# A change to a kernel

A Trainium2 kernel in Tile. Each change is traced through the code before it is run; then its result is given, and at the end why.

## The inputs

From the reference program:

~~~python
D_MODEL = 1024
BATCH = 1
SEQ = 1024
DEPTH = 2
DEC_BATCH = 1
DEC_SEQ = 32
PAST_LEN = 256
CHUNK = 64
N_A = DEPTH // 2
N_B = DEPTH - N_A
POOL_WINDOWS = (2, 4, 8, 16)
POOL_GROUP = D_MODEL // 8
POOL_WIDTH = 4 * POOL_GROUP
POOL_HIST = max(POOL_WINDOWS) - 1
N_DIFF_HEADS = 4
DIFF_HEAD_DIM = D_MODEL // 16
DIFF_V_DIM = 2 * DIFF_HEAD_DIM
DIFF_Q_WIDTH = N_DIFF_HEADS * 2 * DIFF_HEAD_DIM
DIFF_OUT_WIDTH = N_DIFF_HEADS * DIFF_V_DIM
N_MEM = 256
N_MEM_HEADS = 4
MEM_HEAD_DIM = D_MODEL // 8
MEM_WIDTH = N_MEM_HEADS * MEM_HEAD_DIM
MIX_IN = POOL_WIDTH + MEM_WIDTH
MIX_OUT = POOL_WIDTH + MEM_WIDTH
D_FF = 4 * D_MODEL
Q_BLOCK = 128
EPS = 1e-6
kernel_name = "yoco_pool_diffattn_streaming_step"
_drawn_inputs = setup_inputs
def setup_inputs(seed: int = 0) -> dict:
    key = jax.random.key(seed)
    ks = iter(jax.random.split(key, 32))
    f32 = jnp.float32
    nrm = lambda shape, s=1.0: jax.random.normal(next(ks), shape, f32) * s
    gain = lambda shape: 1.0 + 0.05 * jax.random.normal(next(ks), shape, f32)
    return {
        "x_prompt": nrm((BATCH, SEQ, D_MODEL)),
        "x_sample": nrm((DEC_BATCH, DEC_SEQ, D_MODEL)),
        "mem_prompt": nrm((BATCH, N_MEM, D_MODEL)),
        "cache_k": nrm((DEC_BATCH, PAST_LEN, N_DIFF_HEADS, DIFF_V_DIM)),
        "cache_v": nrm((DEC_BATCH, PAST_LEN, N_DIFF_HEADS, DIFF_V_DIM)),
        "cache_mem_k": nrm((DEPTH, DEC_BATCH, N_MEM, N_MEM_HEADS, MEM_HEAD_DIM)),
        "cache_mem_v": nrm((DEPTH, DEC_BATCH, N_MEM, N_MEM_HEADS, MEM_HEAD_DIM)),
        "state_pool": nrm((N_A, DEC_BATCH, POOL_HIST, POOL_WIDTH)),
        "g_attn": gain((DEPTH, D_MODEL)),
        "w_in": nrm((DEPTH, D_MODEL, MIX_IN), D_MODEL ** -0.5),
        "w_out": nrm((DEPTH, MIX_OUT, D_MODEL), MIX_OUT ** -0.5),
        "g_mem": gain((DEPTH, D_MODEL)),
        "w_mem_kv": nrm((DEPTH, D_MODEL, 2 * MEM_WIDTH), D_MODEL ** -0.5),
        "g_ffn": gain((DEPTH, D_MODEL)),
        "w_ff1": nrm((DEPTH, D_MODEL, D_FF), D_MODEL ** -0.5),
        "w_ff2": nrm((DEPTH, D_FF, D_MODEL), D_FF ** -0.5),
        "w_pool": nrm((N_A, 4, POOL_GROUP, POOL_GROUP), POOL_GROUP ** -0.5),
        "pool_scale": gain((N_A, POOL_WIDTH)),
        "lambda_qk": nrm((N_B, 4, DIFF_HEAD_DIM), 0.1),
        "g_subln": gain((N_B, DIFF_V_DIM)),
        "g_kv": gain((D_MODEL,)),
        "w_kv": nrm((D_MODEL, 2 * N_DIFF_HEADS * DIFF_V_DIM), D_MODEL ** -0.5),
        "g_final": gain((D_MODEL,)),
    }
def setup_inputs(seed=0):
    import zlib
    import numpy as np
    out = dict(_drawn_inputs(seed))
    spreads = {}
    factors = {'g_subln': 4.257}
    for name, (base, spread) in spreads.items():
        noise = np.random.default_rng([zlib.crc32(name.encode()), seed]).standard_normal(out[name].shape)
        drawn = base * np.exp(spread * noise) if base else spread * noise
        out[name] = __import__('jax').numpy.asarray(drawn.astype(out[name].dtype))
    for name, factor in factors.items():
        out[name] = (out[name] * factor).astype(out[name].dtype)
    return out
~~~

## The kernel

This version passes the check below. Parts that the changes do not touch are left out, as marked.

~~~python
import math
from contextlib import ExitStack
import numpy as np
import concourse.bass as bass
import concourse.tile as tile
from concourse import mybir
F32 = mybir.dt.float32
F32R = mybir.dt.float32r
AF = mybir.ActivationFunctionType
ALU = mybir.AluOpType
AX = mybir.AxisListType
D = 1024
SEQ = 1024
NS = 32
NT = SEQ + NS
GW = 352
NG = 3
C = 8
PAST = 256
EPS = 1e-6
LAM_INIT = 0.8 - 0.6 * math.exp(-0.3)
SLOPES = [2.0 ** (-2 * (h + 1)) for h in range(4)]
SC_MEM = 128.0 ** -0.5
SC_DIFF = 64.0 ** -0.5
NB = 16
NW = 8
NRAW = 6
NWB = 14
STEPS = 44
LAG = 22
ORDER = (2, 0, 1)
YOFF = 896
GA, GM, GF, GKV, GFIN, PSC, GSUB = 0, 16, 32, 48, 56, 64, 68
class Kern:
    def __init__(self, ctx, tc, t):
        self.ctx, self.tc, self.nc, self.t = ctx, tc, tc.nc, t
    def mm3(self, ps, ah, al, bh, bl, first, last, more=False):
        mm = self.nc.tensor.matmul
        mm(ps, lhsT=ah, rhs=bh, start=first, stop=False, skip_group_check=more)
        mm(ps, lhsT=ah, rhs=bl, start=False, stop=False, skip_group_check=more)
        mm(ps, lhsT=al, rhs=bh, start=False, stop=last, skip_group_check=more)
    def split(self, hi, lo, src, lo_eng=None):
        self.nc.scalar.copy(hi, src)
        (lo_eng or self.nc.vector).tensor_tensor(lo, src, hi.bitcast(F32), ALU.subtract)
# ... lines 45 to 69 left out
    def raw_tile(self, src):
        raw = self.wpool.tile([128, 4, 128], F32, tag="wraw", name="wraw", bufs=NRAW)
        self.nc.sync.dma_start(raw.rearrange("p a b -> p (a b)"), src)
        return raw
    def weight_load(self):
        if self.wstop:
            return
        w = next(self.wlist, None)
        if w is None:
            self.wstop = True
        else:
            self.wraw.append(([self.raw_tile(w[0][:, 512 * a:512 * a + 512]) for a in range(2)],) + w[1:])
    def part(self, src, eng):
        pool, n = self.wdest
        hi = pool.tile([128, 4, 128], F32R, tag="whi", name="whi", bufs=n)
        lo = pool.tile([128, 4, 128], F32R, tag="wlo", name="wlo", bufs=n)
        self.nc.scalar.copy(hi, src)
        eng.tensor_tensor(lo, src, hi.bitcast(F32), ALU.subtract)
        return hi, lo
    def weight_split(self):
        nc = self.nc
        if not self.wraw:
            self.weight_load()
        if not self.wraw:
            return
        raws, gcol, eng = self.wraw.pop(0)
        if gcol is not None:
            for a, raw in enumerate(raws):
                g = self.gains[:, gcol + 4 * a:gcol + 4 * a + 4].unsqueeze(2).broadcast_to([128, 4, 128])
                nc.gpsimd.tensor_tensor(raw, raw, g, ALU.mult)
        self.wready.append([self.part(raw, eng) for raw in raws])
    def weight(self):
        while len(self.wready) < 1 + self.ahead:
            n = len(self.wready)
            self.weight_split()
            if len(self.wready) == n:
                break
        return self.wready.pop(0)
    def dense(self, ps, W, g):
        for _ in self.g_dense(ps, W, g):
            pass
    def g_dense(self, ps, W, g, chunks=range(C)):
        for c in chunks:
            hi, lo = W[c // 4]
            self.mm3(ps, hi[:, c % 4, :], lo[:, c % 4, :], self.xh[g][:, c, :], self.xl[g][:, c, :],
                     c == 0, c == C - 1)
            yield 0.45
        if chunks[-1] == C - 1:
            self.tick()
    def stile(self):
        return self.xtile() if self.xbanks else self.sctile()[:, :512]
    def xtile(self):
        return self.psum.tile([128, 512], F32, tag="xb", name="xb", bufs=4)
    def banks(self, name, xbanks):
        self.xbanks = xbanks
        return self.tc.tile_pool(name=name, bufs=1, space=bass.MemoryType.PSUM, reuse_waits="tile")
    def mmtile(self):
        return self.psum.tile([128, 512], F32, tag="mm", name="mm", bufs=2)
    def dntile(self):
        return self.psum.tile([128, 512], F32, tag="dn", name="dn", bufs=2)
    def sctile(self):
        return self.psum.tile([128, 1024], F32, tag="sc", name="sc", bufs=2)
    def alloc_x(self, g):
        h = self.xpool.tile([128, C, GW], F32R, tag=f"xh{g}", name=f"xh{g}")
        l = self.xpool.tile([128, C, GW], F32R, tag=f"xl{g}", name=f"xl{g}")
        self.xh[g], self.xl[g] = h, l
    def after(self, tiles, fn):
        self.pend.append([tiles, fn])
    def tick(self):
        due = [x for x in self.pend if x[0] <= 1]
        self.pend = [[n - 1, fn] for n, fn in self.pend if n > 1]
        for _, fn in due:
            fn()
    def sumsq_add(self, acc, x, first, pool, N=GW, tag="sq", eng=None):
        nc = self.nc
        if first:
            nc.scalar.activation(acc, x, AF.Square)
            return
        sq = pool.tile([128, N], F32, tag=tag, name="sq", bufs=2)
        nc.scalar.activation(sq, x, AF.Square)
        (eng or nc.vector).tensor_tensor(acc, acc, sq, ALU.add)
    def rstd(self, acc, n, r, pool=None, tile=None, out=False):
        nc = self.nc
        N = r.shape[-1]
        ps = (tile or self.stile)()[:, :N]
# ... lines 155 to 157 left out
        y = (pool or self.base).tile([128, N], F32, tag="rs_y", name="rs_y", bufs=1)
        nc.scalar.activation(y, ps, AF.Ln, bias=self.epsc, scale=1.0 / n)
# ... lines 160 to 165 left out
    def new_rs(self, g):
        self.rs[g] = self.xpool.tile([128, GW], F32, tag=f"rs{g}", name=f"rs{g}")
        return self.rs[g]
    def take(self, x, g, c, gcol=None, pool=(1, 3, 5)):
        h, lo = self.xh[g][:, c, :], self.xl[g][:, c, :]
        if gcol is None:
            self.split(h, lo, x, self.nc.gpsimd if c in pool else self.nc.vector)
            return
        gain = self.gains[:, gcol + c:gcol + c + 1]
        self.nc.scalar.mul(h, x, gain)
        self.nc.vector.scalar_tensor_tensor(lo, x, gain, h.bitcast(F32), ALU.mult, ALU.subtract)
    def setup(self):
        nc, t, ctx, tc = self.nc, self.t, self.ctx, self.tc
        self.done = set()
        self.pu, self.pend, self.last_exp, self.last_add = {}, [], None, None
        self.wlist, self.wraw, self.wready, self.ahead, self.wstop = self.weights(), [], [], 1, False
        self.base = ctx.enter_context(tc.tile_pool(name="base", bufs=1))
        self.dram = ctx.enter_context(tc.tile_pool(name="dram", bufs=1, space=bass.MemoryType.DRAM))
        nc.scalar.preload_act_table_set("natural_log_exp_and_others")
        self.wpool = ctx.enter_context(tc.tile_pool(name="wpool", bufs=1))
        self.wdest = self.wpool, NW
        self.xpool = ctx.enter_context(tc.tile_pool(name="xpool", bufs=1))
        self.xh, self.xl, self.rs = [None] * NG, [None] * NG, [None] * NG
        b = self.base
        self.gains = b.tile([128, 69], F32, name="gains")
        nc.sync.dma_start(self.gains, t["gains"])
        self.ones = b.tile([128, 128], F32, name="ones")
        nc.vector.memset(self.ones, 1.0)
        self.epsc = b.tile([128, 1], F32, name="epsc")
        nc.vector.memset(self.epsc, EPS)
        self.kscr = [[self.dram.tile([128, 256], F32, name=f"kscr{l}{h}") for h in range(4)] for l in range(2)]
        self.vscr = [[self.dram.tile([128, 2, 128], F32, name=f"vscr{l}{h}") for h in range(4)] for l in range(2)]
        self.oscr = [[self.dram.tile([128, NT], F32, name=f"oscr{l}{c}") for c in range(8)] for l in range(2)]
        self.xscr = [self.dram.tile([128, C, GW], F32, name=f"xscr{g}") for g in range(NG)]
    def setup_late(self, b):
        nc, t = self.nc, self.t
        self.dtab = b.tile([128, 1152], F32R, name="dtab")
        self.slid = b.tile([128, 4, 128], F32R, name="slid")
        self.dists = b.tile([128, 288], F32, name="dists")
        self.claim(b, (("os", 512, 2),))
        nc.sync.dma_start(self.dists, t["dists"])
        for i in range(0, 1152, 384):
            dt = b.tile([128, 384], F32, tag="os", name="dt", bufs=2)
# ... lines 209 to 212 left out
        lq = b.tile([128, 388], F32, tag="os", name="lq", bufs=2)
# ... lines 214 to 221 left out
        self.lam = b.tile([128, 1], F32, name="lam")
        nc.vector.tensor_scalar(self.lam, ex[:, 0:1], ex[:, 1:2], LAM_INIT, ALU.subtract, ALU.add)
        self.gsub = b.tile([128, 1], F32, name="gsub")
        nc.vector.tensor_scalar(self.gsub, self.gains[:, GSUB:GSUB + 1], 1.0 - LAM_INIT, None, ALU.mult)
    def mem_load(self, p):
        self.mx = p.tile([128, C, 256], F32, name="memx", tag="memx")
        self.nc.sync.dma_start(self.mx, self.t["mem"])
    def mem_rstd(self, p):
        self.mr = p.tile([128, 256], F32, tag="mr", name="mr")
        acc = p.tile([128, 256], F32, tag="mks", name="macc", bufs=2)
        for c in range(C):
            self.sumsq_add(acc, self.mx[:, c, :], c == 0, p, 256, "mvs", self.nc.gpsimd)
        self.rstd(acc, D, self.mr)
    def mem_gain(self, l, p):
        for _ in self.mem_gains(l, p):
            pass
    def mem_gains(self, l, p):
        nc = self.nc
        self.mh = p.tile([128, C, 256], F32R, tag="mh", name="mh")
        self.ml = p.tile([128, C, 256], F32R, tag="ml", name="ml")
        for c in range(C):
            k = GM + 8 * l + c
            g = self.gains[:, k:k + 1]
            nc.scalar.mul(self.mh[:, c, :], self.mx[:, c, :], g)
            nc.vector.scalar_tensor_tensor(self.ml[:, c, :], self.mx[:, c, :], g, self.mh[:, c, :].bitcast(F32),
                                           ALU.mult, ALU.subtract)
            yield
    def mem_parts(self, p):
        yield from self.mem_gains(0, p)
        self.mem_rstd(p)
    def mem_kv(self, l, j, p):
        nc, t = self.nc, self.t
        W = self.weight()
        ps = self.dntile()[:, :256]
# ... lines 256 to 260 left out
        s = p.tile([128, 256], F32, tag="mks", name="mks", bufs=2)
# ... lines 262 to 267 left out
    def mem_v(self, l, j, s, p):
        nc, t = self.nc, self.t
        pt = self.dntile()[:, :256]
        for a in range(2):
            nc.tensor.transpose(pt[:, 128 * a:128 * a + 128], s[:, 128 * a:128 * a + 128], self.ident)
        s2 = p.tile([128, 2, 128], F32, tag="mvs", name="mvs", bufs=2)
        nc.scalar.copy(s2.rearrange("p a b -> p (a b)"), pt)
        nc.sync.dma_start(t["mem_v"][l, j - 4], s2)
        nc.sync.dma_start(self.vscr[l][j - 4], s2)
    def mem_project(self, l, h, p, out, qs, gate=()):
        nc = self.nc
        W = self.weight()
        for key in gate:
            yield from self.until(key)
        q = [self.qp.tile([128, 2, 512], F32R, tag="q", name="mq", bufs=self.nq) for a in range(2)]
        for g in range(NG):
            ps = self.dntile()[:, :GW]
            yield from self.g_dense(ps, W, g)
            qf = p.tile([128, GW], F32, tag="qf", name="qf", bufs=2)
            nc.vector.tensor_tensor(qf, ps, self.rs[g], ALU.mult)
# ... lines 288 to 295 left out
    def mem_load_kv(self, l, h, p):
        nc, t = self.nc, self.t
        kr = p.tile([128, 256], F32, tag="mkr", name="mkr", bufs=1)
        nc.sync.dma_start(kr, self.kscr[l][h])
        k = p.tile([128, 2, 256], F32R, tag="mk", name="mk", bufs=self.nmk)
        v = p.tile([128, 2, 2, 128], F32R, tag="mv", name="mv", bufs=self.nmk)
        self.split(k[:, 0], k[:, 1], kr)
        vr = p.tile([128, 2, 128], F32, tag="mkr", name="mvr", bufs=1)
        nc.sync.dma_start(vr, self.vscr[l][h])
        self.split(v[:, 0], v[:, 1], vr)
        return k, v
    def mem_scores(self, p, kv, q, key):
# ... lines 308 to 310 left out
        for i in range(4):
            qc = slice(128 * i, 128 * i + 128)
            self.mm3(sc[:, 256 * i:256 * i + 256], q[:, 0, qc], q[:, 1, qc], k[:, 0], k[:, 1], True, True)
            if i < 3:
                yield 0.33
# ... lines 316 to 322 left out
    def mem_values(self, l, h, half, p, kv, pr):
# ... lines 324 to 326 left out
        for a in range(2):
# ... lines 328 to 331 left out
            ph = p.tile([128, 512], F32R, tag="aTh", name="aTh", bufs=2)
            pl = p.tile([128, 512], F32R, tag="aTl", name="aTl", bufs=2)
            self.split(ph, pl, pt)
            parts.append((ph, pl))
            yield 0.6
        po = self.mmtile()
        for a in range(2):
            self.mm3(po, v[:, 0, a], v[:, 1, a], parts[a][0], parts[a][1], a == 0, a == 1)
            yield 0.65
        o = p.tile([128, 512], F32, tag="os", name="mo", bufs=2)
        nc.scalar.copy(o, po)
        nc.sync.dma_start(self.oscr[l][4 + h][:, 512 * half:512 * half + 512], o)
    def mem_sample(self, l, p, qs):
        nc, t = self.nc, self.t
        kc = self.qp.tile([128, 4, 256], F32, tag="q", name="mkc", bufs=self.nq)
        vc = self.qp.tile([128, 4, 2, 128], F32, tag="q", name="mvc", bufs=self.nq)
# ... lines 348 to 351 left out
        for h in range(4):
            nc.tensor.matmul(sc[NS * h:NS * h + NS, :256], lhsT=qs[:, h, :], rhs=kc[:, h, :], start=True, stop=True)
        pr, rs = self.softmax(p, sc, 128, 1, 256, SC_MEM)
        nc.gpsimd.tensor_scalar(pr, pr, rs[:, 0:1], 1.0, ALU.mult, ALU.mult)
# ... lines 356 to 359 left out
        aT = p.tile([128, 256], F32, tag="aTh", name="msT", bufs=2)
        nc.scalar.copy(aT, pt)
        yield from self.wait(2)
        po = self.mmtile()[:, :128]
        for h in range(4):
            for a in range(2):
                b = 128 * a + NS * h
                nc.tensor.matmul(po[:, NS * h:NS * h + NS], lhsT=vc[:, h, a, :], rhs=aT[:, b:b + NS],
                                 start=a == 0, stop=a == 1)
        o = p.tile([128, 4, NS], F32, tag="os", name="oss", bufs=2)
        nc.scalar.copy(o.rearrange("p a b -> p (a b)"), po)
        for h in range(4):
            nc.sync.dma_start(self.oscr[l][4 + h][:, SEQ:], o[:, h, :])
        yield 0.6
    def mem_unit(self, l, p, fill, qq, sample):
        for h in range(4):
            self.need(fill, qq, h)
            with self.tc.issue_after(self.last_exp.ins) if self.last_exp else ExitStack():
                kv = self.mem_load_kv(l, h, p)
            self.last_exp = None
            if h == 3:
                self.side.append(sample)
            for half in range(2):
                yield from self.backlog(2)
                yield from self.mem_scores(p, kv, qq[h][half], ("m", l, h, half))
                self.later(3, self.mem_values(l, h, half, p, kv, self.mem_pr))
    def until(self, key):
        while key not in self.done:
            yield None
    def wait(self, w):
        while w > 0:
            yield 1.0
            w -= 1.0
    def drive(self, units, fill, ratio):
        self.queue, self.side, self.round = [], [], 0
        for unit in units:
            while self.step(unit, fill, ratio):
                pass
        idle = iter(())
        while self.queue or self.side:
            self.step(idle, fill, ratio)
    def step(self, unit, fill, ratio):
        w = next(unit, None)
        alive = w is not None
        owed = w or 0.0
# ... lines 405 to 425 left out
    def weave(self, main, other):
        for i, w in enumerate(main):
            yield w
            if i % 2:
                next(other, None)
        for _ in other:
            pass
    def backlog(self, n):
        while len(self.queue) > n:
            yield 0.3
    def later(self, rounds, gen):
        self.queue.append((self.round + rounds, gen))
    def need(self, fill, where, k):
        while k not in where:
            t = next(fill, 0.0)
            assert t is not None or k in where
    def softmax(self, p, sc, P, n, W, scale, tag="pA3"):
        nc = self.nc
        st = p.tile([128, 16], F32, tag="st", name="st", bufs=4)
        pr = p.tile([128, n * W], F32, tag=tag, name="pr", bufs=2)
        nc.vector.tensor_reduce(st[:P, 0:n], sc[:P, :n * W].rearrange("p (a b) -> p a b", a=n), AX.X, ALU.max)
        nc.vector.tensor_scalar(st[:P, 4:4 + n], st[:P, 0:n], -scale, None, ALU.mult)
        for i in range(n):
            s = slice(W * i, W * i + W)
            nc.scalar.activation(pr[:P, s], sc[:P, s], AF.Exp, bias=st[:P, 4 + i:5 + i], scale=scale,
                                 accum_out=st[:P, 8 + i:9 + i])
        nc.vector.reciprocal(st[:P, 12:12 + n], st[:P, 8:8 + n])
        return pr, st[:, 12:16]
    def pool_tile(self, g):
        nc, t = self.nc, self.t
        U = self.qp.tile([128, 30 + SEQ + NS], F32, tag="q", name="U", bufs=self.nq)
        nc.gpsimd.memset(U[:, 0:15], 0.0)
        nc.sync.dma_start(U[:, 15 + SEQ:30 + SEQ], t["hist"][g])
        return U
    def pool_dense(self, W, U, gg, tile=None):
        nc = self.nc
        ps = (tile or self.dntile)()[:, :GW]
        yield from self.g_dense(ps, W, gg)
        n = min(GW, SEQ - gg * GW)
        nc.vector.tensor_tensor(U[:, 15 + gg * GW:15 + gg * GW + n], ps[:, :n], self.rs[gg][:, :n], ALU.mult)
        if n < GW:
            nc.vector.tensor_tensor(U[:, 30 + SEQ:], ps[:, n:], self.rs[gg][:, n:], ALU.mult)
    def pool_project(self, g, p):
        W = self.weight()
        U = self.pool_tile(g)
        for gg in range(NG):
            yield from self.pool_dense(W, U, gg)
        self.pu[g] = U
    def pool_diff(self, g, p, U, out):
        nc, t = self.nc, self.t
        w = 2 << g
        E = 30 + SEQ + NS
# ... lines 478 to 481 left out
        for k in range(g + 1):
            lo, sh = (2 << k) - 1, 1 << k
            dst = self.qp.tile([128, E], F32, tag="q", name="S", bufs=self.nq)
# ... lines 485 to 488 left out
        e = p.tile([128, 16], F32, tag="edge", name="edge", bufs=1)
# ... lines 490 to 496 left out
        dh = self.qp.tile([128, NT], F32R, tag="q", name="dh", bufs=self.nq)
        dl = self.qp.tile([128, NT], F32R, tag="q", name="dl", bufs=self.nq)
# ... lines 499 to 503 left out
    def pool_out(self, g, p, d):
        dh, dl = d
        nc = self.nc
        sc = self.gains[:, PSC + g:PSC + g + 1]
        for gg in range(NG):
            s = slice(gg * GW, (gg + 1) * GW)
            ps = self.mmtile()[:, :GW]
            self.mm3(ps, self.wph[:, g, :], self.wpl[:, g, :], dh[:, s], dl[:, s], True, True)
            o = p.tile([128, GW], F32, tag="os", name="po", bufs=2)
            nc.scalar.mul(o, ps, sc)
            nc.sync.dma_start(self.oscr[0][g][:, s], o)
            yield 0.45
    def mix0(self, U, mp):
        nc, t = self.nc, self.t
        with self.tc.tile_pool(name="att0", bufs=1, reuse_waits="tile") as p:
            qs = p.tile([128, 4, NS], F32, name="mqs")
            self.claim(p, (("qf", GW, 2), ("st", 16, 4), ("pA3", 1024, 2), ("aTh", 512, 2), ("aTl", 512, 2),
                           ("mkr", 256, 1), ("mk", 512, 1), ("mv", 512, 1), ("os", 512, 2)))
            self.icnt = p.tile([128, 16], F32, name="icnt")
            nc.sync.dma_start(self.icnt, t["icnt"])
            W = [self.weight() for _ in range(2)]
# ... lines 525 to 529 left out
            wr = p.tile([128, 4, 128], F32, tag="pA3", name="wpr", bufs=2)
            self.wph = mp.tile([128, 4, 128], F32R, tag="wph", name="wph")
            self.wpl = mp.tile([128, 4, 128], F32R, tag="wpl", name="wpl")
# ... lines 533 to 536 left out
    def claim(self, p, tags):
        for tag, n, bufs in tags:
            p.tile([128, n], F32, tag=tag, name=tag, bufs=bufs)
    def mix0_drive(self, p, mp, dd, qq, qs, U):
        fill = self.fill0(p, mp, dd, qq, qs, U)
        self.drive([self.mem_unit(0, p, fill, qq, self.mem_sample(0, p, qs))], fill, 1.9)
        for w in fill:
            assert w is not None
    def fill0(self, p, mp, dd, qq, qs, U):
        def kv(*js):
            for j in js:
                yield from self.mem_kv(0, j, mp)
# ... lines 549 to 567 left out
    def diff_project(self, h, p, out, smp):
        nc, t = self.nc, self.t
        W = self.weight()
        kst = self.pd.tile([128, NT], F32, tag="kst", name="kst", bufs=1)
        for g in ORDER if h == 0 else range(NG):
            ps = self.dntile()[:, :GW]
            yield from self.g_dense(ps, W, g)
            nc.vector.tensor_tensor(kst[:, g * GW:(g + 1) * GW], ps, self.rs[g], ALU.mult)
        nc.sync.dma_start(t["kT"][h], kst)
        W = self.weight()
        if h:
            yield from self.until(("v", h - 1))
        vst = self.pd.tile([128, NT], F32, tag="vst", name="vst", bufs=1)
        for g in range(NG):
            ps = self.dntile()[:, :GW]
            yield from self.g_dense(ps, W, g)
            nc.vector.tensor_tensor(vst[:, g * GW:(g + 1) * GW], ps, self.rs[g], ALU.mult)
        nc.sync.dma_start(t["vT"][h], vst)
        W = self.weight()
        Q = []
        for g in range(NG):
            ps = self.dntile()[:, :GW]
            yield from self.g_dense(ps, W, g)
            qf = p.tile([128, GW], F32, tag="qf", name="qf", bufs=2)
            nc.vector.tensor_tensor(qf, ps, self.rs[g], ALU.mult)
# ... lines 593 to 595 left out
            while lo < end:
# ... lines 597 to 599 left out
                if len(Q) == n:
                    Q.append(self.qp.tile([128, 2, 2, 256], F32R, tag="q", name="Q", bufs=self.nq))
# ... lines 602 to 614 left out
    def diff_keys(self, h, d, p, smp):
        nc = self.nc
        kst = d["kst"]
        KS = self.pd.tile([128, 2, SEQ], F32R, tag="ks", name="KS", bufs=1)
# ... lines 619 to 627 left out
    def diff_vals(self, h, d, p, smp):
        nc = self.nc
        vst = d["vst"]
        V = self.pd.tile([128, 2, 8, 128], F32R, tag="v", name="V", bufs=1)
# ... lines 632 to 645 left out
    def combine(self, p, P, W, p0, p1, r0, lr1):
        nc = self.nc
        nc.scalar.mul(p1[:P, :W], p1[:P, :W], lr1)
        nc.vector.scalar_tensor_tensor(p0[:P, :W], p0[:P, :W], r0, p1[:P, :W], ALU.mult, ALU.subtract)
    def diff_scores(self, h, pair, p, d, A):
# ... lines 651 to 653 left out
        KS = d["KS"]
        for i in (2 * pair, 2 * pair + 1):
            qc = slice((i % 2) * 128, (i % 2) * 128 + 128)
            Wi = max(256, 128 * (i + 1))
            st = self.pd.tile([128, 8], F32, tag="std", name="std", bufs=4)
            prs = []
            for c in range(2):
# ... lines 661 to 664 left out
                for k in range(0, Wi, n):
                    y = k - 128 * i + YOFF
                    o = sc[:, k:k + n]
                    nc.tensor.matmul(o, lhsT=self.slid[:, h, :], rhs=self.dtab[:, y:y + n], start=True, stop=False)
                    nc.tensor.matmul(o, lhsT=q[:, c, 0, qc], rhs=KS[:, c, k:k + n], start=False, stop=False)
                    nc.tensor.matmul(o, lhsT=q[:, c, 1, qc], rhs=KS[:, c, k:k + n], start=False, stop=True)
                nc.vector.tensor_reduce(st[:, c:c + 1], sc, AX.X, ALU.max)
                nc.vector.tensor_scalar(st[:, 2 + c:3 + c], st[:, c:c + 1], -SC_DIFF, None, ALU.mult)
                if c:
                    pr = p.tile([128, Wk], F32, tag="p1", name="pr", bufs=1)
                else:
                    pr = (p if pair % 2 else self.pd).tile([128, Wk], F32, tag=f"pA{2 + pair % 2}", name="pr", bufs=2)
# ... lines 677 to 690 left out
    def diff_values(self, h, pair, p, d, A):
        nc = self.nc
        V = d["V"]
        nk = 2 * (pair + 1)
        po = None
        for kk in range(0, nk + 2, 2):
            if kk:
                if po is None:
                    po = self.mmtile()[:, :256]
                for a in range(2):
                    k = kk - 2 + a
                    self.mm3(po, V[:, 0, k, :], V[:, 1, k, :], ah[:, 256 * a:256 * a + 256],
                             al[:, 256 * a:256 * a + 256], k == 0, k == nk - 1)
            if kk < nk:
                pt = self.mmtile()
# ... lines 706 to 710 left out
                ah = p.tile([128, 512], F32R, tag="aTh", name="aTh", bufs=2)
                al = p.tile([128, 512], F32R, tag="aTl", name="aTl", bufs=2)
                self.split(ah, al, pt)
                yield 0.9
        of = p.tile([128, 256], F32, tag="of", name="of", bufs=2)
        nc.scalar.copy(of, po)
        s = slice(256 * pair, 256 * pair + 256)
        self.side.append(self.subln(p, of, 256, lambda o: nc.sync.dma_start(self.oscr[1][h][:, s], o)))
        yield 0.6
    def subln(self, p, of, n, store):
        nc = self.nc
        sq = p.tile([128, n], F32, tag="sq", name="sq", bufs=1)
        nc.scalar.activation(sq, of, AF.Square)
        yield from self.wait(2)
        r = p.tile([128, n], F32, tag="rs_r", name="rs_r", bufs=1)
        self.rstd(sq, 128, r, p, self.mmtile)
        nc.vector.scalar_tensor_tensor(of, of, self.gsub, r, ALU.mult, ALU.mult)
        store(of)
        yield 0.4
    def diff_sample(self, p, smp):
        nc, t = self.nc, self.t
        sc = self.sctile()
        kv = self.pd.tile([128, 2, 4, 256], F32, tag="ks", name="kvc", bufs=1)
# ... lines 734 to 737 left out
        for h in range(4):
            for c in range(2):
                b = slice(64 * c, 64 * c + 64)
                o = sc[NS * h:NS * h + NS, 512 * c:512 * c + 288]
                nc.tensor.matmul(o[:, :256], lhsT=smp["q"][b, h, :], rhs=kc[b, h, :], start=True, stop=True)
                nc.tensor.matmul(o[:, 256:], lhsT=smp["q"][b, h, :], rhs=smp["k"][b, h, :], start=True, stop=True)
            yield 1.0
        sb = self.pd.tile([128, 2 * 288], F32, tag="pA2", name="sb", bufs=2)
# ... lines 746 to 756 left out
        aT = p.tile([128, 384], F32, tag="aTh", name="dsT", bufs=2)
        nc.scalar.copy(aT[:, :256], pt[:, :256])
        nc.scalar.copy(aT[:NS, 256:], pt[:NS, 256:384])
        yield from self.wait(2)
        po = self.mmtile()[:, :128]
        for h in range(4):
            o = po[:, NS * h:NS * h + NS]
            for a in range(2):
                b = 128 * a + NS * h
                nc.tensor.matmul(o, lhsT=vc[:, h, a, :], rhs=aT[:, b:b + NS], start=a == 0, stop=False)
            nc.tensor.matmul(o, lhsT=smp["v"][:, h, :], rhs=aT[:NS, 256 + NS * h:256 + NS * h + NS],
                             start=False, stop=True)
        of = p.tile([128, 128], F32, tag="of", name="ofs", bufs=2)
        nc.scalar.copy(of, po)
        yield 0.6
        def store(o):
            for h in range(4):
                nc.sync.dma_start(self.oscr[1][h][:, SEQ:], o[:, NS * h:NS * h + NS])
        yield from self.subln(p, of, 128, store)
    def diff_unit(self, p, fill, dd, smp):
        for h in range(4):
# ... lines 778 to 783 left out
            for pair in range(4):
                A = []
# ... lines 786 to 789 left out
    def mix1(self):
        self.nq, self.nmk = 4, 1
        with self.tc.tile_pool(name="attd", bufs=1, reuse_waits="tile") as self.pd, \
                self.tc.tile_pool(name="att1", bufs=1, reuse_waits="tile") as p:
# ... lines 794 to 802 left out
            smp = {"q": p.tile([128, 4, NS], F32, name="qsd"), "k": p.tile([128, 4, NS], F32, name="ksd"),
                   "v": p.tile([NS, 4, 128], F32, name="vsd")}
            qs = p.tile([128, 4, NS], F32, name="mqs")
            fill = self.fill1(p, dd, qq, smp, qs)
            self.drive([self.diff_unit(p, fill, dd, smp), self.mem_unit(1, p, fill, qq, self.mem_sample(1, p, qs))], fill, 0.8)
    def fill1(self, p, dd, qq, smp, qs):
        for h in range(4):
            yield from self.diff_project(h, p, dd, smp)
        gates = [[("s", 3, 1)], [("s", 3, 3)], [("m", 1, 0, 1)], [("m", 1, 1, 1)]]
        for h in range(4):
            yield from self.mem_project(1, h, p, qq, qs, gates[h])
    def tail(self, l):
        nc, t = self.nc, self.t
        xin = t["xT"] if l == 0 else self.xscr
        with self.tc.tile_pool(name=f"s{l}", bufs=1, reuse_waits="tile") as sp, \
                self.tc.tile_pool(name=f"ff{l}", bufs=1, reuse_waits="tile") as p:
            o = [sp.tile([128, C, GW], F32, tag=f"s{g}", name=f"o{g}") for g in range(NG)]
# ... lines 820 to 827 left out
            x = [p.tile([128, C, GW], F32, name=f"x{g}") for g in range(NG)]
# ... lines 829 to 834 left out
            with self.tc.tile_pool(name=f"out{l}", bufs=1, reuse_waits="tile") as po:
                self.claim(po, (("whi", 512, 2), ("wlo", 512, 2), ("xf", 4 * GW, 4)))
                self.project(l, sp, p, po, x, acc)
            with self.tc.tile_pool(name=f"h2{l}", bufs=1, reuse_waits="tile") as ph:
                self.claim(ph, (("ws", 512, 3),) + tuple((k, GW, 1) for k in ("b11", "b12", "b21", "b22", "g1")))
                self.ff(l, sp, p, ph, x, acc)
    def sum_tile(self, p, g):
        pool = p if g < 2 else self.xpool
        return pool.tile([128, GW], F32, tag=f"acc{g}", name=f"acc{g}")
    def bank(self):
        self.turn += 1
        if self.turn < 8:
            return (self.xtile if self.turn < 4 else self.dntile if self.turn < 6 else self.mmtile)()[:, :GW]
        return (self.dntile, self.dntile, self.mmtile, self.mmtile)[self.turn % 4]()[:, :GW]
    def project(self, l, sp, p, po, x, acc):
        nc = self.nc
        self.turn = -1
        def added(g, j, ps):
            nc.vector.tensor_tensor(x[g][:, j, :], x[g][:, j, :], ps, ALU.add)
            self.sumsq_add(acc[g], x[g][:, j, :], j == first[g], p, eng=nc.gpsimd if g < 1 else None)
        first = (0, 0, 3)
        W = {j: self.weight() for j in range(3)}
        open_ = [(g, j, self.bank()) for g in range(2) for j in range(3)]
        for cs in (range(7), range(7, 8)):
            for g, j, ps in open_:
                for _ in self.g_dense(ps, W[j], g, cs):
                    pass
                if cs[-1] == 7:
                    added(g, j, ps)
        self.ahead = 0
        for j in range(3, 8):
            self.wdest = (po, 2) if j == 3 else (self.wpool, NW)
            W[j] = self.weight()
        for g in range(2):
            for j in range(3, 8):
                ps = self.bank()
                self.dense(ps, W[j], g)
                added(g, j, ps)
            if g == 0:
                self.after(1, lambda: self.operands0(l, sp, po, x[0], acc[0]))
        more = self.operands1(l, sp, p, po, x[1], acc[1])
        for n, j in enumerate((3, 4, 5, 6, 7, 0, 1, 2)):
            ps = self.bank()
            self.dense(ps, W[j], 2)
            added(2, j, ps)
            if n < 3:
                self.wdest = (po, 2) if n == 0 else (self.wpool, NW)
                W[n] = self.weight()
            if n:
                next(more, None)
        for _ in more:
            pass
        self.ahead = 1
        self.weight_load()
    def norm(self, l, g, x, c, out):
        k = GF + 8 * l + c
        self.nc.vector.scalar_tensor_tensor(out, x[:, c, :], self.gains[:, k:k + 1], self.rs[g], ALU.mult, ALU.mult)
        return out
    def operand(self, name, pool, tag):
        self.X[name] = pool.tile([128, 2, 4, GW], F32R, tag=tag, name=name)
    def put(self, name, s, src, pool=False):
        self.split(self.X[name][:, 0, s, :], self.X[name][:, 1, s, :], src[:, s, :], self.nc.gpsimd if pool else None)
    def normed(self, l, g, x, half, po):
        out = po.tile([128, 4, GW], F32, tag="xf", name="xf", bufs=4)
        for c in range(0, 4, 2):
            for i in (c, c + 1):
                self.norm(l, g, x, 4 * half + i, out[:, i, :])
            yield out, slice(c, c + 2)
    def operands0(self, l, sp, po, x, acc):
        self.rs[0] = self.rstd(acc, D, self.new_rs(0), out=True)
        self.X, self.x0 = {}, []
        for half, name in enumerate(("B11", "B21")):
            self.operand(name, sp, f"s{half}")
            for out, s in self.normed(l, 0, x, half, po):
                self.put(name, s, out)
            self.x0.append(out)
    def operands1(self, l, sp, p, po, x, acc):
        def sub(out, a, b):
            for s in (slice(0, 2), slice(2, 4)):
                self.nc.vector.tensor_tensor(out[:, s], a[:, s], b[:, s], ALU.subtract)
                yield s
        b11, b21 = self.x0
        self.rs[1] = self.rstd(acc, D, self.new_rs(1), out=True)
        self.operand("B22", sp, "s2")
        for name, tag in (("T1", "xh0"), ("T2", "xl0"), ("T3", "xh1"), ("T4", "xl1")):
            self.operand(name, self.xpool, tag)
        for b22, s in self.normed(l, 1, x, 1, po):
            self.put("B22", s, b22)
        yield
        for b12, s in self.normed(l, 1, x, 0, po):
            pass
        for name, out, a, b in (("T1", b11, b12, b11), ("T3", b12, b22, b12), ("T2", b22, b22, b11),
                                ("T4", b21, b21, b22)):
            yield
            for s in sub(out, a, b):
                self.put(name, s, out)
    def operands2(self, l, ph, x, acc):
        self.rs[2] = self.rstd(acc, D, self.new_rs(2), out=True)
        yield
        self.alloc_x(2)
        for c in range(C):
            xg = self.norm(l, 2, x, c, ph.tile([128, GW], F32, tag="h2h", name="xf", bufs=5))
            self.split(self.xh[2][:, c, :], self.xl[2][:, c, :], xg, self.nc.gpsimd if c % 2 else None)
            yield
    def ff(self, l, sp, p, ph, x, acc):
        self.l, self.p, self.ph = l, p, ph
        self.at, self.jobs = 0, []
        self.wdest = self.wpool, NW
        self.raws, self.A, self.H = {}, {}, {}
        for b in range(NB):
# ... lines 945 to 957 left out
        for _ in self.ff1_first():
            self.pos()
            if self.at > 4:
                next(third, None)
        second = self.second(x)
        for b in range(1, NB):
            for _ in self.ff1(b):
                self.pos()
                if self.at > STEPS + LAG:
                    next(second, None)
        for _ in second:
            pass
        while self.jobs:
            self.jobs.pop(0)[1]()
        self.wstop = False
        self.ff2_last(l, p, x)
    def second(self, x):
        for b in range(NWB):
            yield from self.ff2_pair(b, x)
    def job(self, at, fn):
        self.jobs.append((at, fn))
    def pos(self):
        self.at += 1
        while self.jobs and self.jobs[0][0] <= self.at:
            self.jobs.pop(0)[1]()
    def block(self, kind, b, k):
        u, i = (k % 2, k // 2) if kind == "a" else (k // 2, k % 2)
        src = self.t["w_ff1" if kind == "a" else "w_ff2"][32 * self.l + 2 * b + i]
        self.raws[kind, b, k] = self.raw_tile(src[:, 512 * u:512 * u + 512])
    def plan_weights(self, kind, b, at, loads, sums, parts):
        nc = self.nc
        S = {}
        def raw(k):
            return self.raws[kind, b, k]
        def add(k):
            S[k] = S[2] if k == 4 else self.ph.tile([128, 4, 128], F32, tag="ws", name="ws", bufs=3)
            x, y, op = ((2, 3, ALU.add), (1, 0, ALU.subtract), (0, 2, ALU.subtract), (1, 2, ALU.subtract))[k - 1]
            x = S[1] if k == 2 else raw(x)
            y = S[2] if k == 4 else raw(y)
            nc.vector.tensor_tensor(S[k], x, y, op)
        def part(k):
            src = S[int(k[1])] if k[0] == "S" else raw(("A11", "A12", "A21", "A22").index(k))
            self.A[kind, b, k] = self.part(src, self.low(kind, k))
# ... lines 1001 to 1012 left out
    def low(self, kind, k):
        return self.nc.vector
    def role(self, k, b=0):
        pool, tag, bufs = {"p1": (self.xpool, "rs0", 1), "u2": (self.xpool, "rs1", 1), "G2": (self.xpool, "rs2", 1),
                           "T4": (self.xpool, "acc2", 1), "u3": (self.p, "acc0", 1), "T1": (self.p, "acc1", 1),
                           "T2": (self.p, "sq", 2), "T3": (self.p, "sq", 2),
                           "G1": (self.ph, "g1", 1) if b % 2 else (self.base, "rs_y", 1)}.get(
            k, (self.ph, k.lower(), 1))
        return pool.tile([128, GW], F32, tag=tag, name=k.lower(), bufs=bufs)
    def hidden(self, b, k, src, h=None):
        h = h or self.role(k, b)
        self.nc.scalar.activation(h, src, AF.Relu)
        self.nc.scalar.activation(h, h, AF.Square)
        self.H[b][k] = h
    def steps(self, ps, b, a, x, first=True, last=True, more=False):
        hi, lo = self.A["a", b, a]
        for c in range(4):
            if isinstance(x, int):
                bh, bl = self.xh[2][:, 4 * x + c, :], self.xl[2][:, 4 * x + c, :]
            else:
                bh, bl = self.X[x][:, 0, c, :], self.X[x][:, 1, c, :]
            self.mm3(ps, hi[:, c, :], lo[:, c, :], bh, bl, first and c == 0, last and c == 3, more)
            yield
    def onto(self, ps, b, a, x):
        yield from self.steps(ps, b, a, x, first=False, more=True)
    def plain(self, ps, b, i):
        for n in (0, 1) if i == 1 else (1, 0):
            yield from self.steps(ps, b, f"A{i}{n + 1}", n, n == i - 1, n != i - 1)
        self.hidden(b, f"G{i}", ps)
    def copy(self, k, ps):
        out = self.role(k)
        self.nc.scalar.copy(out, ps)
        return out
    def sum_of(self, b, k, x, ps):
        h = self.role(k)
        self.nc.vector.tensor_tensor(h, x, ps, ALU.add)
        self.hidden(b, k, h, h)
    def ff1(self, b):
        u, z = self.D[b % 2], self.D[1 - b % 2]
        self.H[b] = {}
        yield from self.steps(u, b, "A11", "B11")
        p1 = self.copy("p1", u)
        yield from self.plain(z, b, 1)
        yield from self.onto(u, b, "S2", "T2")
        u2 = self.copy("u2", u)
        yield from self.steps(z, b, "A12", "B21")
        self.sum_of(b, "B11", p1, z)
        yield from self.onto(u, b, "S3", "T3")
        u3 = self.copy("u3", u)
        yield from self.steps(z, b, "S1", "T1")
        self.sum_of(b, "B22", u3, z)
        yield from self.onto(u, b, "A22", "T4")
# ... lines 1065 to 1068 left out
    def ff1_first(self):
        u, z = self.D
        m = [self.mmtile()[:, :GW] for _ in range(2)]
        self.H[0] = {}
        yield from self.steps(u, 0, "A11", "B11")
        p1 = self.copy("p1", u)
        yield from self.steps(m[0], 0, "A12", "B21")
        self.sum_of(0, "B11", p1, m[0])
        yield from self.steps(z, 0, "S1", "T1")
        yield from self.onto(u, 0, "S2", "T2")
        u2 = self.copy("u2", u)
        yield from self.steps(m[1], 0, "S4", "B22")
        b12 = self.role("B12")
        self.nc.vector.tensor_tensor(b12, u2, m[1], ALU.add)
# ... lines 1083 to 1091 left out
    def hidden_part(self, b, k, place=None):
        if place is None:
            t = ("h2", 5) if k[0] != "G" else (k.lower(), 1)
            hi = self.ph.tile([128, GW], F32R, tag=t[0] + "h", name="h2h", bufs=t[1])
            lo = self.ph.tile([128, GW], F32R, tag=t[0] + "l", name="h2l", bufs=t[1])
        else:
            hi, lo = place[:, 0], place[:, 1]
        self.split(hi, lo, self.H[b][k], self.nc.gpsimd)
        self.H[b][k, "p"] = hi, lo
    def plan_hidden(self, b, at):
        def sub(out, a, c):
            h = self.H[b]
            h[out] = self.role(out)
            self.nc.gpsimd.tensor_tensor(h[out], h[a], h[c], ALU.subtract)
        for k, o in (("B11", -7), ("G1", -3), ("G2", -2), ("B22", 4), ("B21", 5), ("T2", 9), ("T1", 13), ("T3", 14),
                     ("T4", 33)):
            self.job(at + o, lambda k=k: self.hidden_part(b, k))
        for o, out, a, c in ((-27, "T1", "B12", "B11"), (-25, "T2", "B22", "T1"), (-23, "T3", "B22", "B12"),
                             (2, "T4", "B21", "T2")):
            self.job(at + o, lambda out=out, a=a, c=c: sub(out, a, c))
    def ff2_pair(self, b, x):
        nc = self.nc
        H = self.H[b]
        X = [self.xtile()[:, :GW] for _ in range(4)]
        def add(g, j, u, ps):
            xj = x[g][:, j + 4 * u, :]
            nc.vector.tensor_tensor(xj, xj, ps, ALU.add)
        def product(ps, a, k, j, first=True, last=True, more=False):
            hi, lo = self.A["r", b, a]
            self.mm3(ps, hi[:, j, :], lo[:, j, :], *H[k, "p"], first, last, more)
        def chain(a, k, j, g, u, first=False):
            product(X[j], a, k, j, first, True, not first)
            yield
            add(g, j, u, X[j])
        def plain(u, a1, a2, j):
            ps = self.mmtile()[:, :GW]
            product(ps, a1, "G1", j, True, False)
            yield
            product(ps, a2, "G2", j, False, True)
            yield
            add(2, j, u, ps)
        for j in range(4):
            yield from chain("A11", "B11", j, 0, 0, True)
        for j in range(4):
            yield from plain(0, "A11", "A12", j)
# ... lines 1137 to 1143 left out
        Y = {}
        for n, j in ((1, 0), (0, 0), (1, 1), (0, 1), (2, 0), (0, 2), (2, 1), (1, 2), (0, 3), (1, 3), (2, 2), (2, 3)):
# ... lines 1146 to 1151 left out
            else:
                product(Y[j], "S4", "B22", j, False, True, True)
            yield
            add(1, j, 2 - n, Y[j])
# ... lines 1156 to 1159 left out
    def plan_last(self, sp):
        place = []
        def late(k):
            n = len(place) % 4
            t = sp.tile([128, 4, 2, GW], F32R, tag=f"s{len(place) // 4}", name="h2") if n == 0 else place[-1]
            place.append(t)
            self.hidden_part(NB - 1, k, t[:, n])
        at = STEPS * (NB - 1)
# ... lines 1168 to 1178 left out
    def row(self, b, k):
        self.A["r", b, k] = self.part(self.raws["r", b, k], self.low("r", k))
    def ff2_last(self, l, p, x):
# ... lines 1182 to 1184 left out
        for g in ORDER:
            if l == 0:
                self.alloc_x(g)
            for j in range(8):
# ... lines 1189 to 1196 left out
                if l and g == ORDER[-1] and j == 7:
                    sq = p.tile([128, GW], F32, tag="sq", name="sq", bufs=2)
# ... lines 1199 to 1216 left out
    def finish(self, l, g, p, x, acc):
        nc = self.nc
        r = self.new_rs(g)
        self.rstd(acc, D, r)
        if l:
            for c in range(C):
                e = nc.gpsimd if g != ORDER[-1] or c % 3 == 2 else nc.vector
                e.tensor_tensor(x[:, c, :], x[:, c, :], r, ALU.mult)
                nc.sync.dma_start(self.t["y"][g, :, c], x[:, c, :])
    def x_dma(self, g, xg):
        nc, t = self.nc, self.t
        for a in range(4):
            nc.sync.dma_start(xg[:, 2 * a:2 * a + 2], t["xT"][g, :, 2 * a:2 * a + 2])
    def x_split(self, g, xg):
        self.alloc_x(g)
        for c in range(C):
            self.take(xg[:, c, :], g, c, GA)
    def x_rstd(self, g, xg, p):
        nc = self.nc
        acc = [p.tile([128, GW], F32, tag=f"acc{i}", name=f"acc{g}{i}", bufs=2) for i in range(2)]
        for c in range(C):
# ... lines 1238 to 1241 left out
            else:
                sq = p.tile([128, GW], F32, tag="sqp", name="sqp", bufs=2)
# ... lines 1244 to 1246 left out
    def start(self):
        nc, t, tc = self.nc, self.t, self.tc
        with tc.tile_pool(name="pre", bufs=1, reuse_waits="tile") as pre:
            x = [pre.tile([128, C, GW], F32, name=f"x{g}") for g in reversed(range(NG))][::-1]
# ... lines 1251 to 1255 left out
            self.ident = self.base.tile([128, 128], F32, name="ident")
# ... lines 1257 to 1265 left out
    def run(self):
        self.setup()
        self.nq, self.nmk = 6, 1
        with self.tc.tile_pool(name="mem", bufs=1, reuse_waits="tile") as mp:
            self.claim(mp, (("wph", 512, 1), ("wpl", 512, 1), ("memx", 2048, 1), ("mh", 2048, 1), ("ml", 2048, 1),
                            ("mr", 256, 1), ("mks", 256, 2), ("mvs", 256, 2)))
            with self.tc.tile_pool(name="mq0", bufs=1, reuse_waits="tile") as self.qp:
                U = [self.pool_tile(g) for g in range(2)]
# ... lines 1274 to 1282 left out
def _tables():
    ident = np.eye(128, dtype=np.float32)
    pidx = np.arange(128)[:, None]
    y = np.arange(1152)[None, :] - YOFF
    dtab = -np.abs(pidx - y).astype(np.float32)
    vis = (y // 64) <= (pidx // 64)
    dtab = np.where(vis, dtab, np.float32(-2.0 ** 100)).astype(np.float32)
    dists = -np.abs(PAST + np.arange(NS)[:, None] - np.arange(PAST + NS)[None, :]).astype(np.float32)
    dists = np.concatenate([dists * np.float32(8.0 * s) for s in SLOPES])
    icnt = np.broadcast_to((1.0 / np.arange(1, 17, dtype=np.float32)).astype(np.float32), (128, 16))
    return {"ident": ident, "dtab": dtab, "dists": dists, "icnt": np.ascontiguousarray(icnt)}
def _pack_in(w):
    d, n = w.shape
    return w.reshape(d // 128, 128, n // 128, 128).transpose(2, 1, 0, 3).reshape(n // 128, 128, d)
def _tokens(xp, xs):
    x = np.concatenate([xp[0], xs[0]], axis=0)
    return x.reshape(NG, GW, C, 128).transpose(0, 3, 2, 1)
def _cols(*vs):
    return np.concatenate([np.asarray(v).reshape(-1, 128).T for v in vs], axis=1)
def kernel(**inputs):
# ... lines 1303 to 1326 left out
    for k, v in arr.items():
        v = np.ascontiguousarray(v)
        arrays["in_" + k] = v
        t[k] = nc.dram_tensor("in_" + k, v.shape, mybir.dt.from_np(v.dtype), kind="ExternalInput").ap()
    for k, s in outs.items():
        t[k] = nc.dram_tensor("out_" + k, s, F32, kind="ExternalOutput").ap()
# ... lines 1333 to 1347 left out
~~~

## The check

Each version is built for the chip and then run in the instruction-level simulator with its race detector on. The run must end, and the outputs must be finite and agree with the reference within bounds. A version can fail by a data race, a semaphore race, a deadlock, NaN or inf, wrong values, a read of memory that it has not written, or a refusal by the build. The simulator fills memory that was never written with NaN and refuses most reads of bytes that still belong to an earlier tile. Tile gives a tile its slot at its first write; tiles of one tag take their slots in the order in which the code first writes them, while other ready work may be reordered; a deadlock over slots is found when the kernel is built. The race detector takes semaphore waits and drains, with what follows from them, as order. Queue order serves between TensorE's matmuls and transposes, except in the row-tile case below; on another engine it does not order a compute instruction's write after an earlier compute instruction's read, whatever the distance. It also counts as data races, when nothing orders them, two engines on one PSUM bank and 32-partition quadrant, reads included; two matmuls from different row tiles of one tiling mode into one bank and quadrant; and two Pool instructions in which different Q7 cores both read or both write the same 16 partitions, the cores being counted from each operand's start partition. A wait on an engine's compute instruction covers its earlier compute instructions. Most reads of SBUF or PSUM bytes last written under another tensor's name are refused, padding included.

## Change 1, to the kernel above

~~~diff
--- before.py
+++ after.py
@@ -38,7 +38,7 @@
         mm = self.nc.tensor.matmul
         mm(ps, lhsT=ah, rhs=bh, start=first, stop=False, skip_group_check=more)
         mm(ps, lhsT=ah, rhs=bl, start=False, stop=False, skip_group_check=more)
-        mm(ps, lhsT=al, rhs=bh, start=False, stop=last, skip_group_check=more)
+        self.last_mm = mm(ps, lhsT=al, rhs=bh, start=False, stop=last, skip_group_check=more)
     def split(self, hi, lo, src, lo_eng=None):
         self.nc.scalar.copy(hi, src)
         (lo_eng or self.nc.vector).tensor_tensor(lo, src, hi.bitcast(F32), ALU.subtract)
@@ -105,8 +105,11 @@
             if len(self.wready) == n:
                 break
         return self.wready.pop(0)
-    def dense(self, ps, W, g):
-        for _ in self.g_dense(ps, W, g):
+    def dense(self, ps, W, g, turn=False):
+        steps = self.g_dense(ps, W, g)
+        with self.tc.issue_after(self.last_mm.ins) if turn else ExitStack():
+            next(steps)
+        for _ in steps:
             pass
     def g_dense(self, ps, W, g, chunks=range(C)):
         for c in chunks:
@@ -868,14 +871,14 @@
         for g in range(2):
             for j in range(3, 8):
                 ps = self.bank()
-                self.dense(ps, W[j], g)
+                self.dense(ps, W[j], g, True)
                 added(g, j, ps)
             if g == 0:
                 self.after(1, lambda: self.operands0(l, sp, po, x[0], acc[0]))
         more = self.operands1(l, sp, p, po, x[1], acc[1])
         for n, j in enumerate((3, 4, 5, 6, 7, 0, 1, 2)):
             ps = self.bank()
-            self.dense(ps, W[j], 2)
+            self.dense(ps, W[j], 2, True)
             added(2, j, ps)
             if n < 3:
                 self.wdest = (po, 2) if n == 0 else (self.wpool, NW)
~~~

### Trace

1. The diff, hunk by hunk.
- Hunk 1, `mm3`: the third matmul's return value is kept in `self.last_mm`. Operands and flags are the same.
- Hunk 2, `dense`: new argument `turn`. When true, the first `next(steps)` runs inside `self.tc.issue_after(self.last_mm.ins)`. The rest of the generator runs outside it.
- Hunk 3, `project`, loop `for g in range(2)`: `dense` is called with `turn=True`. It touches PSUM tags xb, dn, mm through `bank()`, the weights `W[3..7]`, and `xh[g]`, `xl[g]`.
- Hunk 3 as well, `project`, group 2 loop: the same, with weights in the order 3, 4, 5, 6, 7, 0, 1, 2.
No tile, tag, shape, `bufs` or index is altered.

2. Is `self.last_mm` set before the first read? `setup` does not initialise it. The read sits in the conditional `... if turn else ExitStack()`, so it is evaluated only for `turn=True`, which only `project` passes. Before the first such call, `project` runs `for cs in (range(7), range(7, 8))` over `open_`, and each `g_dense` there calls `mm3`. The attribute therefore exists at the first read.

3. Is `.ins` a valid handle? The kernel already uses `self.tc.issue_after(self.last_exp.ins)` in `mem_unit`. The line that sets `last_exp` is left out. `last_mm` is the return value of an engine builder call, the kind of object on which Bass chains `.then_inc`. No printed line shows a matmul returning a different kind of object. This stays a small residual risk of a refusal.

4. What is traced inside the `with` block? `next(steps)` runs `g_dense` up to its first `yield 0.45`, that is c = 0: `hi, lo = W[0]`, then three matmuls into `ps`, the first with `start=True`. `self.tick()` comes after the loop and runs when the outer `for _ in steps` exhausts the generator, outside the block. So `operands0`, which `after(1, ...)` schedules and which holds `rstd` with its own PSUM work, gets no new edge. The argument `self.last_mm.ins` is evaluated on entry, before `mm3` overwrites `last_mm`, so no matmul gets an edge to itself.

5. What are the new edges? `issue_after` adds a no-sync edge from each instruction traced in the block on the same engine to the given instruction. Here that is three TensorE matmuls per `dense` call. Trips by hand, with `self.turn` starting at -1:
- `open_` takes turns 0 to 5: four xb tiles, then two dn tiles. The last `mm3` is (g=1, j=2), c = 7, into the dn tile of turn 5.
- Between it and the first `dense`, `self.weight()` runs five times. Its printed lines trace DMA, ScalarE, VectorE and GpSimd work only.
- (g=0, j=3): turn 6, mm tile, edge to the last matmul of turn 5.
- (0, 4): turn 7, mm tile, edge to the last matmul of turn 6.
- (0, 5): turn 8, 8 % 4 = 0, dn tile. (0, 7) is turn 10, mm.
- (1, 3): turn 11, mm. Its `tick` fires `operands0`. The matmul lines of `rstd` are left out; if they go through `mm3`, `last_mm` then names that matmul, which is still earlier in program order than (1, 4).
- (1, 7): turn 15, mm.
- Group 2: turns 16 to 23, dn, dn, mm, mm twice. The last trip, n = 7, j = 2, has an edge to the last `mm3` traced before it.
Every edge points from a later-traced instruction to an earlier-traced one.

6. Can the edges close a cycle through data dependencies? Data dependencies are also drawn from later-traced to earlier-traced instructions. A union of edges that all point backwards in trace order has no cycle.

7. Can the edges close a cycle through PSUM slots? The dn tag has 2 slots. Turn 8 needs the slot of turn 4 to be released, which needs `added(1, 1, ps)`, traced earlier. Turn 10 (mm) needs turn 6 released, by `added(0, 3, ps)`. Turn 16 needs turn 12, turn 23 needs turn 19. In each case the release depends on instructions traced before the new first write. Tiles of one tag are first written in code order, so a later tile cannot take the slot first. `rstd` uses `stile`, whose xb tiles of turns 0 to 3 are freed by the `added` calls of the open phase. Program order is a feasible schedule for PSUM.

8. Can they close a cycle through weight slots? Does any earlier `dense` need a slot that only a later `dense` frees? Each weight takes two whi and two wlo tiles, with NW = 8 in `wpool`. W0, W1, W2 and the look-ahead weight fill 8 slots. With `ahead = 0`, j = 3 pops the ready one without a split. Then W4, W5, W6 take the slots of W0, W1, W2, freed by the open phase. W7 would be a fifth pair: W3 to W7 must all stay live until group 2, which is 10 tiles against 8.

9. That count disagrees with NW = 8 and with the `(po, 2)` destination at j == 3, so step 8 is recounted. The call with j == 3 is meant to split into `po`, so W3 was not ready beforehand; the value of `ahead` on entry is set in lines left out (`tail`, `run`). With W3 in `po` (2 tiles), W4 takes wpool slots 7 and 8, and W5, W6, W7 take those of W0, W1, W2: 8 in `wpool`. In group 2, new W0 goes to `po` after the dense on W3 (n = 0), W1 after W4 (n = 1), W2 after W5 (n = 2). Each first write is traced after the last read of the slot it reuses. W0, W1, W2 are read at n = 5, 6, 7, after those writes. No earlier `dense` waits on a later one.

10. Operand slots. `operands0` writes B11 and B21 in tags s0, s1; `operands1` writes s2 and tags xh0, xl0, xh1, xl1. `operands1` is a generator whose first `next` comes at n = 1, after all reads of `xh[0]` and `xh[1]`. The earlier holders of s0 to s2 are read in lines of `tail` that are left out. The `dense` calls read none of these new tiles, so the edges do not wait on them.

11. Races and values. The edges only remove freedom from the scheduler; Tile still adds every semaphore wait that the data dependencies need. Each group keeps `start=True` at c = 0 and its own bank-sized tile of [128, 512] fp32. The Trainium skill, "PSUM — Partial Sum Buffer", states that matmuls start and complete in program order; all of these use full 128-row operands, so the row-tile exception does not apply. Summation order within each group is unchanged, so values are the same.

12. Weighing. No fault is certain. The riskiest new element is the edge into the first matmuls of a `dense` whose slot waits on a release, for instance turn 8 or the reloaded W0. It is closed by `W[n] = self.weight()` and `ps = self.bank()` standing after the last readers of the slots they reuse. A scheduler deadlock or a refusal of `.ins` remains possible but unsupported by the printed lines. The version is expected to pass.

Verdict before the run: it passes the check (chance of passing: 90 in 100).

### Result

The version deadlocked.

~~~text
DeadlockException: Deadlock detected!
Tile whi_2922 (needed by I-2924, InstTensorCopy from kernel.py::86) is waiting for a slot of tag 'whi' (without tag= or offset=, a tile's tag is its name) of pool 'wpool' (bufs=8); all of that tag's slots are held by whi_2704, whi_2708, whi_2886, whi_2890, whi_2898, whi_2902, whi_2910, whi_2914.
Tile wraw_3579 (needed by I-3580, InstDMACopy from kernel.py::72) is waiting for a slot of tag 'wraw' (without tag= or offset=, a tile's tag is its name) of pool 'wpool' (bufs=6); all of that tag's slots are held by wraw_2918, wraw_2920, wraw_3318, wraw_3320, wraw_3383, wraw_3385.
If the tiles on a line above must be live at the same time, raise bufs= for their tag or give some of them another tag.
  line 1336, in kernel: with tile.TileContext(nc) as tc, ExitStack() as ctx:
~~~

## Trying a fix

Step 8 counted the fault and step 9 wrongly withdrew it. With `ahead` at 1, fetching W2 also splits W3 into `wpool` (whi_2704, whi_2708). At j == 3 `weight()` pops that ready entry, so `(po, 2)` receives nothing. W4, W5 and W6 hold 2886 to 2914; whi_2922 is W7's and waits for W3, whose last reader is the group 2 `dense` at n = 0. Formerly that `dense` could be scheduled before W7's first use. The edges from `turn=True` put it behind. The wraw line follows: 2918 and 2920 are W7's, and the other four are likely W1's and W2's reloads. The repair must house five weights without dropping the edges: direct W4, the first one split there, to `po`, and let the reload after W4's last reader, W1, use `po`.

~~~diff
--- before.py
+++ after.py
@@ -867,5 +867,5 @@
         self.ahead = 0
         for j in range(3, 8):
-            self.wdest = (po, 2) if j == 3 else (self.wpool, NW)
+            self.wdest = (po, 2) if j == 4 else (self.wpool, NW)
             W[j] = self.weight()
         for g in range(2):
@@ -882,5 +882,5 @@
             added(2, j, ps)
             if n < 3:
-                self.wdest = (po, 2) if n == 0 else (self.wpool, NW)
+                self.wdest = (po, 2) if n == 1 else (self.wpool, NW)
                 W[n] = self.weight()
             if n:
~~~

W3, W5, W6 and W7 fill the eight `wpool` slots and W4 fills the two of `po`, for whi and wlo alike. Reloads W0, W1 and W2 replace W3, W4 and W5 after their last reads, so the chained order needs no slot from a later `dense`. No space is added. The risk is that `po` is written earlier, over memory of a former pool, or that the fixed order hides another slot wait in the omitted lines; a pass is likely. Chance of passing: 88 in 100.

The patched version passed the check.

The run confirms that the five weights fit under the chained order; each hunk alone was not run, nor was the patched version run on a chip. The patch cures the fault and keeps all three of the change's hunks. The sentence "Formerly that `dense` could be scheduled before W7's first use" does not explain how W7 got a slot. That `dense` is turn 16, on a dn tile, and could go ahead, but W3 is also read at turn 11, whose mm tile is first written after that of turn 10, W7's. W3 could therefore not be released in time.

## Why change 1 failed

Tiles of one tag are first written in code order, but tiles of different tags may overtake each other. That protected the passing kernel, likely through W4 rather than W3: W4 is read at turns 7 (mm), 12 and 17 (both dn). From turn 8 on, the dn tiles before turn 17 serve W3 to W6, so all three reads could precede turn 10 (mm), W7's first use, and free slots for it.

`issue_after(self.last_mm.ins)` chains each later `dense` behind turn 10, across tags. The wait is then a circle: turn 10 waits for W7, W7 for a slot, and each slot for a read behind turn 10.

On a chip. The build stops while the instructions are being ordered, so no program exists and nothing reaches a chip.

The trace in hindsight. Step 8 reached the cause: "W3 to W7 must all stay live until group 2, which is 10 tiles against 8."

Step 9 discarded it: "The call with j == 3 is meant to split into `po`, so W3 was not ready beforehand". It inferred state from intent and assumed the passing kernel was feasible in program order. It also placed `ahead` in lines left out, although `setup` prints the value 1 and `project` ends with `self.ahead = 1`.

The mismatch called for asking how the passing kernel survived the count. Step 5's turn list skips turn 12; filling it in from `bank()` shows which weight's readers could overtake turn 10.

Step 9's "No earlier `dense` waits on a later one" is false for (0, 7), and its "Each first write is traced after the last read of the slot it reuses" is false for W7. Step 12 called a scheduler deadlock "possible but unsupported by the printed lines", although step 8 had taken its count from printed lines. The xb that step 1 names for hunk 3 is a harmless slip: from turn 6 on, `bank()` gives only mm and dn tiles. Steps 6 and 7 hold only for data edges and PSUM slots.

To carry over. When a change adds ordering edges such as `issue_after`, count the live tiles of each tag in strict program order, following look-ahead state like `ahead` by hand. If the count exceeds `bufs` in a kernel that passed, look for the reordering that saved it and check whether the new edges forbid it.
